# Moving the attention-probability and first-layer-norm transposes from TensorE to VectorE 32×32 block transposes with a DRAM hop

A Trainium2 kernel in Tile, reviewed for correctness before it was run.

## The reference

~~~python
import math
import jax, jax.numpy as jnp
from jax import lax
import numpy as np
D_MODEL = 1024
BATCH = 1
SEQ = 256
DEPTH = 1
MEM_LEN = 256
POOL_WIDTH = D_MODEL // 2
POOL_WINDOWS = (2, 4, 8, 16)
POOL_GROUP = POOL_WIDTH // len(POOL_WINDOWS)
ATTN_WIDTH = D_MODEL - POOL_WIDTH
ATTN_HEAD_DIM = 64
ATTN_HEADS = ATTN_WIDTH // ATTN_HEAD_DIM
IN_WIDTH = POOL_WIDTH + 3 * ATTN_WIDTH
MOBA_BLOCK = 256
MOBA_TOPK = 3
Q_CHUNK = 16
XATTN_HEADS = 4
XATTN_HEAD_DIM = D_MODEL // XATTN_HEADS
D_FF = -(-8 * D_MODEL // (3 * 256)) * 256
DEEPNORM_ALPHA = (2.0 * DEPTH) ** 0.25
DEEPNORM_BETA = (8.0 * DEPTH) ** -0.25
LN_EPS = 1e-5
kernel_name = "hymba_pool_moba_deepnorm_layer"
def layer_norm(x, g, b):
    xf = x.astype(jnp.float32)
    mu = jnp.mean(xf, axis=-1, keepdims=True)
    var = jnp.mean(jnp.square(xf - mu), axis=-1, keepdims=True)
    return ((xf - mu) * lax.rsqrt(var + LN_EPS) * g + b).astype(x.dtype)
def multiscale_pool(u, w_pool, pool_scale):
    B_, S_, _ = u.shape
    uf = u.astype(jnp.float32)
    cs = jnp.pad(jnp.cumsum(uf, axis=1), ((0, 0), (1, 0), (0, 0)))
    t = jnp.arange(S_)
    groups = []
    for g, w in enumerate(POOL_WINDOWS):
        sl = slice(g * POOL_GROUP, (g + 1) * POOL_GROUP)
        c_hi = cs[:, 1:, sl]
        c_lo = jnp.pad(cs[:, :S_ + 1 - w, sl], ((0, 0), (w - 1, 0), (0, 0)))
        count = jnp.minimum(t + 1, w).astype(jnp.float32)[None, :, None]
        groups.append((c_hi - c_lo) / count - uf[..., sl])
    pooled = jnp.stack(groups, axis=2)
    mixed = jnp.einsum('bsgc,gcd->bsgd', pooled, w_pool.astype(jnp.float32))
    return (mixed.reshape(B_, S_, POOL_WIDTH) * pool_scale).astype(u.dtype)
def moba_attention(q, k, v):
    B_, S_, H, Dh = q.shape
    nb = -(-S_ // MOBA_BLOCK)
    s_pad = nb * MOBA_BLOCK
    pad = ((0, 0), (0, s_pad - S_), (0, 0), (0, 0))
    q, k, v = [jnp.pad(a, pad).transpose(0, 2, 1, 3) for a in (q, k, v)]
    kb = k.reshape(B_, H, nb, MOBA_BLOCK, Dh)
    vb = v.reshape(B_, H, nb, MOBA_BLOCK, Dh)
    k_mean = jnp.mean(kb.astype(jnp.float32), axis=3)
    topk = min(MOBA_TOPK, nb - 1)
    scale = ATTN_HEAD_DIM ** -0.5
    n_chunks = -(-S_ // Q_CHUNK)
    gather_blocks = jax.vmap(jax.vmap(lambda tab, ix: tab[ix]))
    def chunk_fn(ci):
        q0 = ci * Q_CHUNK
        blk = q0 // MOBA_BLOCK
        qc = lax.dynamic_slice_in_dim(q, q0, Q_CHUNK, axis=2)
        k_own = lax.dynamic_slice_in_dim(k, blk * MOBA_BLOCK, MOBA_BLOCK, axis=2)
        v_own = lax.dynamic_slice_in_dim(v, blk * MOBA_BLOCK, MOBA_BLOCK, axis=2)
        qpos = q0 + jnp.arange(Q_CHUNK)
        kpos = blk * MOBA_BLOCK + jnp.arange(MOBA_BLOCK)
        s_own = jnp.einsum('bhqd,bhkd->bhqk', qc, k_own,
                           preferred_element_type=jnp.float32) * scale
        s_own = jnp.where(kpos[None, :] <= qpos[:, None], s_own, -jnp.inf)
        if topk > 0:
            gate = jnp.einsum('bhqd,bhnd->bhqn', qc.astype(jnp.float32), k_mean)
            gate = jnp.where(jnp.arange(nb) < blk, gate, -jnp.inf)
            _, idx = lax.top_k(gate, topk)
            valid = idx < blk
            k_sel = gather_blocks(kb, idx)
            v_sel = gather_blocks(vb, idx)
            s_sel = jnp.einsum('bhqd,bhqnkd->bhqnk', qc, k_sel,
                               preferred_element_type=jnp.float32) * scale
            s_sel = jnp.where(valid[..., None], s_sel, -jnp.inf)
            s_sel = s_sel.reshape(B_, H, Q_CHUNK, topk * MOBA_BLOCK)
            p = jax.nn.softmax(jnp.concatenate([s_sel, s_own], axis=-1), axis=-1)
            p_sel = p[..., :topk * MOBA_BLOCK].reshape(B_, H, Q_CHUNK, topk, MOBA_BLOCK)
            p_own = p[..., topk * MOBA_BLOCK:]
            o = (jnp.einsum('bhqnk,bhqnkd->bhqd', p_sel.astype(v.dtype), v_sel,
                            preferred_element_type=jnp.float32)
                 + jnp.einsum('bhqk,bhkd->bhqd', p_own.astype(v.dtype), v_own,
                              preferred_element_type=jnp.float32))
        else:
            p_own = jax.nn.softmax(s_own, axis=-1)
            o = jnp.einsum('bhqk,bhkd->bhqd', p_own.astype(v.dtype), v_own,
                           preferred_element_type=jnp.float32)
        return o.astype(q.dtype)
    out = lax.map(chunk_fn, jnp.arange(n_chunks))
    out = out.transpose(1, 0, 3, 2, 4).reshape(B_, n_chunks * Q_CHUNK, H, Dh)
    return out[:, :S_]
def memory_cross_attention(h, mem, w_xq, w_xkv, w_xo):
    B_, S_, D = h.shape
    M = mem.shape[1]
    q = (h @ w_xq).reshape(B_, S_, XATTN_HEADS, XATTN_HEAD_DIM)
    kv = mem @ w_xkv
    k = kv[..., :D].reshape(B_, M, XATTN_HEADS, XATTN_HEAD_DIM)
    v = kv[..., D:].reshape(B_, M, XATTN_HEADS, XATTN_HEAD_DIM)
    s = jnp.einsum('bshd,bmhd->bhsm', q, k,
                   preferred_element_type=jnp.float32) * (XATTN_HEAD_DIM ** -0.5)
    p = jax.nn.softmax(s, axis=-1)
    o = jnp.einsum('bhsm,bmhd->bshd', p.astype(v.dtype), v).reshape(B_, S_, D)
    return o @ w_xo
def swiglu(h, w_gate, w_up, w_down):
    return (jax.nn.silu(h @ w_gate) * (h @ w_up)) @ w_down
def setup_inputs(seed: int = 0) -> dict:
    key = jax.random.key(seed)
    ks = jax.random.split(key, 20)
    f32 = jnp.float32
    nrm = lambda k, shape, s: jax.random.normal(k, shape, f32) * s
    L, D = DEPTH, D_MODEL
    return {
        "x": nrm(ks[0], (BATCH, SEQ, D), 1.0),
        "mem": nrm(ks[1], (BATCH, MEM_LEN, D), 1.0),
        "w_in": nrm(ks[2], (L, D, IN_WIDTH), D ** -0.5),
        "w_pool": nrm(ks[3], (L, len(POOL_WINDOWS), POOL_GROUP, POOL_GROUP), POOL_GROUP ** -0.5),
        "pool_scale": 1.0 + nrm(ks[4], (L, POOL_WIDTH), 0.02),
        "w_out": nrm(ks[5], (L, D, D), D ** -0.5 * DEEPNORM_BETA),
        "ln1_g": 1.0 + nrm(ks[6], (L, D), 0.02),
        "ln1_b": nrm(ks[7], (L, D), 0.02),
        "w_xq": nrm(ks[8], (L, D, D), D ** -0.5),
        "w_xkv": nrm(ks[9], (L, D, 2 * D), D ** -0.5),
        "w_xo": nrm(ks[10], (L, D, D), D ** -0.5 * DEEPNORM_BETA),
        "ln2_g": 1.0 + nrm(ks[11], (L, D), 0.02),
        "ln2_b": nrm(ks[12], (L, D), 0.02),
        "w_gate": nrm(ks[13], (L, D, D_FF), D ** -0.5),
        "w_up": nrm(ks[14], (L, D, D_FF), D ** -0.5),
        "w_down": nrm(ks[15], (L, D_FF, D), D_FF ** -0.5 * DEEPNORM_BETA),
        "ln3_g": 1.0 + nrm(ks[16], (L, D), 0.02),
        "ln3_b": nrm(ks[17], (L, D), 0.02),
    }
def reference(x, mem, w_in, w_pool, pool_scale, w_out, ln1_g, ln1_b, w_xq, w_xkv, w_xo,
              ln2_g, ln2_b, w_gate, w_up, w_down, ln3_g, ln3_b):
    B_, S_, _ = x.shape
    h = x
    for l in range(DEPTH):
        z = h @ w_in[l]
        u = z[..., :POOL_WIDTH]
        q = z[..., POOL_WIDTH:POOL_WIDTH + ATTN_WIDTH].reshape(B_, S_, ATTN_HEADS, ATTN_HEAD_DIM)
        k = z[..., POOL_WIDTH + ATTN_WIDTH:POOL_WIDTH + 2 * ATTN_WIDTH].reshape(B_, S_, ATTN_HEADS, ATTN_HEAD_DIM)
        v = z[..., POOL_WIDTH + 2 * ATTN_WIDTH:].reshape(B_, S_, ATTN_HEADS, ATTN_HEAD_DIM)
        pool_out = multiscale_pool(u, w_pool[l], pool_scale[l])
        attn_out = moba_attention(q, k, v).reshape(B_, S_, ATTN_WIDTH)
        mix = jnp.concatenate([pool_out, attn_out], axis=-1) @ w_out[l]
        h = layer_norm(DEEPNORM_ALPHA * h + mix, ln1_g[l], ln1_b[l])
        h = layer_norm(DEEPNORM_ALPHA * h + memory_cross_attention(h, mem, w_xq[l], w_xkv[l], w_xo[l]),
                       ln2_g[l], ln2_b[l])
        h = layer_norm(DEEPNORM_ALPHA * h + swiglu(h, w_gate[l], w_up[l], w_down[l]),
                       ln3_g[l], ln3_b[l])
    return h
_drawn_inputs = setup_inputs
def setup_inputs(seed=0):
    import zlib
    import numpy as np
    out = dict(_drawn_inputs(seed))
    spreads = {}
    factors = {'pool_scale': 8.0,
     'ln1_b': 2.761,
     'ln2_g': 2.728,
     'ln2_b': 2.769,
     'ln3_g': 2.861,
     'ln3_b': 2.874}
    for name, (base, spread) in spreads.items():
        noise = np.random.default_rng([zlib.crc32(name.encode()), seed]).standard_normal(out[name].shape)
        drawn = base * np.exp(spread * noise) if base else spread * noise
        out[name] = __import__('jax').numpy.asarray(drawn.astype(out[name].dtype))
    for name, factor in factors.items():
        out[name] = (out[name] * factor).astype(out[name].dtype)
    return out
~~~

## The kernel before

This version passed the check below.

~~~python
from contextlib import ExitStack
import concourse.bass as bass
import concourse.tile as tile
from concourse import mybir
from concourse.masks import make_identity
from concourse._compat import with_exitstack
F32 = mybir.dt.float32
F32R = mybir.dt.float32r
AF = mybir.ActivationFunctionType
OP = mybir.AluOpType
AX = mybir.AxisListType
P = 128
D = 1024
S = 256
T = S // P
KD = D // P
CW = 256
HD = 64
XH = 4
DFF = 2816
FB = DFF // P
NFC = DFF // CW
WINDOWS = (2, 4, 8, 16)
PADW = 16
ALPHA = 2.0 ** 0.25
EPS = 1e-5
NEG = -3.0e38
RAW_BUFS, W_BUFS, AHEAD = 7, 8, 8
A8_BUFS = 9
PR_BUFS = 6
BUSY = 9
def r32(t):
    return t.bitcast(F32)
class Stream:
    def __init__(self, nc, pool):
        self.nc, self.pool = nc, pool
        self.src, self.raws, self.tiles, self.homes = [], [], [], []
        self.loads, self.splits = {}, {}
        self.used, self.held = 0, True
        self.pace, self.asked = 1, 0
        self.cuts = {}
    def add(self, src, parts=2):
        n = src.shape[1] // parts
        first = len(self.src)
        self.src += [src[:, i * n:(i + 1) * n, :] for i in range(parts)]
        return range(first, len(self.src))
    def before(self, number, load):
        self.loads.setdefault(number, []).append(load)
    def before_split(self, number, split):
        self.splits.setdefault(number, []).append(split)
    def fetch(self, upto, queue):
        while len(self.raws) < min(upto, len(self.src)):
            i = len(self.raws)
            for load in self.loads.pop(i, []):
                load()
            src = self.src[i]
            if i < len(self.homes):
                raw = self.homes[i]
            else:
                raw = self.pool.tile(list(src.shape), F32, tag="raw", name=f"w{i}r", bufs=RAW_BUFS)
            for n, s in enumerate(self.parts(i)):
                (queue[n] if isinstance(queue, tuple) else queue).dma_start(raw[:, :, s], src[:, :, s])
            self.raws.append(raw)
    def parts(self, i):
        return self.cuts.get(i, [slice(0, self.src[i].shape[2])])
    def prepare(self, upto, eng=None):
        nc = self.nc
        while len(self.tiles) < min(upto, len(self.src)):
            i = len(self.tiles)
            src = self.src[i]
            for split in self.splits.pop(i, []):
                split()
            self.fetch(i + 1, nc.sync)
            raw = self.raws[i]
            hi = self.pool.tile(list(src.shape), F32R, tag="hi", name=f"w{i}h")
            lo = self.pool.tile(list(src.shape), F32R, tag="lo", name=f"w{i}l")
            for s in self.parts(i):
                nc.scalar.copy(hi[:, :, s], raw[:, :, s])
            (eng or nc.vector).tensor_sub(lo, raw, r32(hi))
            self.tiles.append((hi, lo))
            self.fetch(max(i + 1, len(self.homes)) + RAW_BUFS, nc.sync)
    def get(self, numbers, k):
        n = self.src[numbers[0]].shape[1]
        self.prepare(numbers[k // n] + 1)
        self.asked += 1
        if not self.held and self.asked % self.pace == 0:
            self.prepare(min(self.used + AHEAD, len(self.tiles) + 1))
        hi, lo = self.tiles[numbers[k // n]]
        return hi[:, k % n, :], lo[:, k % n, :]
    def rows(self, numbers):
        return sum(self.src[i].shape[1] for i in numbers)
    def done(self, numbers, k):
        n = self.src[numbers[0]].shape[1]
        if k % n == n - 1:
            self.used += 1
@with_exitstack
def decoder_layer(
    ctx: ExitStack, tc: tile.TileContext, x, x_t, mem_t, w_qkv, w_u, w_pool, pool_scale, w_out,
    ln1_g, ln1_b, w_xq, w_xk, w_xkv, w_xo, ln2_g, ln2_b, w_gu, w_down, ln3_g, ln3_b, out,
):
    nc = tc.nc
    cp = ctx.enter_context(tc.tile_pool(name="const", bufs=1))
    wp = ctx.enter_context(tc.tile_pool(name="weights", bufs=W_BUFS))
    ap = ctx.enter_context(tc.tile_pool(name="acts", bufs=A8_BUFS))
    sp = ctx.enter_context(tc.tile_pool(name="small", bufs=3))
    pa = ctx.enter_context(tc.tile_pool(name="pacc", bufs=4, space=bass.MemoryType.PSUM))
    pb = ctx.enter_context(tc.tile_pool(name="pmisc", bufs=4, space=bass.MemoryType.PSUM))
    ctx.enter_context(tc.manual_schedule())
    early = ctx.enter_context(ExitStack())
    ep = early.enter_context(tc.tile_pool(name="early", bufs=1))
    def a8(name, dt=F32):
        return ap.tile([P, KD, S], dt, tag="a8", name=name)
    def bank(name):
        return pb.tile([P, 512], F32, tag="b", name=name)
    def accbank(name):
        return pa.tile([P, 512], F32, tag="acc", name=name)
    ws = Stream(nc, wp)
    def cols(w, c):
        return ws.add(w[c])
    def rows(w, k0, c0, nk=1, width=D):
        return ws.add(w[k0 * P:(k0 + nk) * P, c0:c0 + width].rearrange("(k p) n -> p k n", p=P), 1)
    def block(w, at, shape):
        j, n = shape
        return w[at:at + P * j * n].rearrange("(p j n) -> p j n", p=P, j=j)
    c_qk = []
    for k in range(KD):
        if k < 3:
            first = [ws.add(block(w_qkv, (2 * k + j) * P * 512, (1, 512)), 1)[0] for j in range(2)]
            c_qk.append(range(first[0], first[1] + 1))
        else:
            c_qk.append(ws.add(block(w_qkv, k * P * 1024, (2, 512)), 1))
    c_v = [ws.add(block(w_qkv, (KD + i) * P * 1024, (2, 512)), 1) for i in range(KD // 2)]
    ws.cuts[0] = [slice(0, 128), slice(128, 256), slice(256, 512)]
    c_u = [cols(w_u, c) for c in range(2)]
    c_xk = [cols(w_xk, c) for c in range(4)]
    c_mix = [rows(w_out, k, 0) for k in range(KD)]
    c_xv = [rows(w_xkv, k, D) for k in range(KD)]
    c_xq = [cols(w_xq, c) for c in range(4)]
    c_xo = [rows(w_xo, k, 0) for k in range(KD)]
    c_gu = [ws.add(w_gu[c], 4) for c in range(NFC)]
    c_dn = [rows(w_down, k, 0) for k in range(FB)]
    xt = ap.tile([P, T, D], F32, tag="a8", name="xt")
    xT = (a8("xTh", F32R), a8("xTl", F32R))
    mT = (a8("mTh", F32R), a8("mTl", F32R))
    def load_x():
        nc.sync.dma_start(xt, x.rearrange("(t p) d -> p t d", p=P))
    xr = a8("xr")
    home = [ap.tile([P, 4, 512], F32, tag="a8", name=f"wr{i}") for i in range(2)]
    ws.homes = [home[0][:, n:n + 1, :] for n in range(4)]
    ws.homes += [home[1][:, 0:1, :], home[1][:, 1:2, :], home[1][:, 2:4, :]]
    def load_xt(k, n=2):
        nc.sync.dma_start(xr[:, k:k + n, :], block(x_t, k * P * S, (n, S)))
    def split_xt(k, n=2):
        split(xT[0][:, k:k + n, :], xT[1][:, k:k + n, :], xr[:, k:k + n, :])
    mr = []
    def load_mem():
        mr.append(a8("mr"))
        nc.sync.dma_start(mr[0], mem_t)
    def split_mem(k):
        split(mT[0][:, k:k + 4, :], mT[1][:, k:k + 4, :], mr[0][:, k:k + 4, :])
    wpl = ep.tile([P, 4, P], F32, name="wpl")
    psc = ep.tile([P, 4], F32, name="psc")
    def load_pool():
        nc.sync.dma_start(wpl, w_pool)
        nc.sync.dma_start(psc, pool_scale)
    gb = {}
    def load_norm(tag, i, v):
        def load():
            gb[tag, i] = nmp.tile([P, D], F32, tag=tag, name=f"{tag}{i}")
            nc.sync.dma_start(gb[tag, i], v[None, :].to_broadcast([P, D]))
        return load
    ws.before(c_v[3][0], load_mem)
    ws.before(c_xk[1][0], load_pool)
    ws.before(c_mix[0][0], load_x)
    ws.before(c_xq[2][0], load_norm("g", 2, ln2_g))
    ws.before(c_xo[0][0], load_norm("b", 2, ln2_b))
    ws.before(c_dn[4][0], load_norm("g", 3, ln3_g))
    ws.before(c_dn[6][0], load_norm("b", 3, ln3_b))
    ident = cp.tile([P, P], F32, name="ident")
    make_identity(nc, ident)
    tri = ep.tile([P, S], F32, name="tri")
    nc.gpsimd.memset(tri, 0.0)
    nc.gpsimd.affine_select(
        out=tri[:, P:], in_=tri[:, P:], compare_op=OP.is_ge, fill=NEG, base=0,
        pattern=[[-1, P]], channel_multiplier=1,
    )
    cnt = ep.tile([P, PADW], F32, name="cnt")
    nc.gpsimd.iota(cnt, pattern=[[1, PADW]], base=1, channel_multiplier=0,
                   allow_small_or_imprecise_dtypes=True)
    mhalf = cp.tile([P, 1], F32, name="mhalf")
    nc.gpsimd.memset(mhalf, -0.5)
    upad = ep.tile([P, 4, PADW + S], F32, name="upad")
    nc.gpsimd.memset(upad[:, :, :PADW], 0.0)
    fac = ep.tile([P, 4, PADW], F32, name="fac")
    def three(ps, w, y, start, stop, part=False):
        (wa, wb), (ya, yb) = w, y
        nc.tensor.matmul(ps, wa, ya, start=start, stop=False, skip_group_check=part)
        nc.tensor.matmul(ps, wa, yb, start=False, stop=False, skip_group_check=part)
        nc.tensor.matmul(ps, wb, ya, start=False, stop=stop, skip_group_check=part)
    def pair(hl, *ix):
        return hl[0][ix], hl[1][ix]
    ALL = slice(None)
    def proj_t(pss, numbers, yT):
        for k in range(KD):
            hi, lo = ws.get(numbers, k)
            y_hi, y_lo = pair(yT, ALL, k)
            for f in range(2):
                s = slice(f * P, (f + 1) * P)
                for n, (w, y) in enumerate(((hi, y_hi), (hi, y_lo), (lo, y_hi))):
                    nc.tensor.matmul(pss[f], w[:, s], y, start=k == 0 and f == 0 and n == 0,
                                     stop=k == KD - 1 and n == 2, skip_group_check=True)
                if f == 1:
                    ws.done(numbers, k)
                yield
    def proj_n(pss, numbers, yT, last=True):
        for k in range(KD):
            for t, ps in pss.items():
                three(ps, pair(yT, ALL, k, slice(t * P, (t + 1) * P)), ws.get(numbers, k), k == 0, k == KD - 1)
            if last:
                ws.done(numbers, k)
            yield
    def proj_rows(acc, chunks, get, pieces, first, last, free, again=False):
        last_k = sum(ws.rows(numbers) for numbers in chunks) - 1
        k0 = 0
        for numbers in chunks:
            nk = ws.rows(numbers)
            for t in sorted({piece[0] for piece in pieces}):
                for j in range(nk):
                    k = k0 + j
                    y = pair(get(k), ALL, slice(t * P, (t + 1) * P))
                    hi, lo = ws.get(numbers, j)
                    for piece in pieces:
                        if piece[0] == t:
                            s = slice(*piece[1:])
                            three(acc[piece], y, (hi[:, s], lo[:, s]), first and k == 0, last and k == last_k,
                                  again)
                    if free and t == pieces[-1][0]:
                        ws.done(numbers, j)
                    yield
            k0 += nk
    def run(gen, n=None):
        while n is None or n > 0:
            if next(gen, gen) is gen:
                return False
            n = None if n is None else n - 1
        return True
    def split(h, l, ps):
        nc.scalar.copy(h, ps)
        nc.vector.tensor_sub(l, ps, r32(h))
    def split_scaled(h, l, ps, scale):
        nc.scalar.mul(h, ps, scale)
        nc.vector.scalar_tensor_tensor(l, ps, scale, r32(h), op0=OP.mult, op1=OP.subtract)
    def transpose_tok(dst, tok, t, k0):
        ps = bank("tp")
        for k in range(4):
            nc.tensor.transpose(ps[:, k * P:(k + 1) * P], tok[:, (k0 + k) * P:(k0 + k + 1) * P], ident)
        ts = slice(t * P, (t + 1) * P)
        split(dst[0][:, k0:k0 + 4, ts], dst[1][:, k0:k0 + 4, ts], ps.rearrange("p (k t) -> p k t", k=4))
    qkT = a8("qkT")
    qT, kT = qkT[:, 0:4, :], qkT[:, 4:8, :]
    def keep_busy(n):
        ps = bank("busy")
        spark = nc.const_aps.tensor(0.0, [P, P], F32)
        for _ in range(n):
            nc.tensor.matmul(ps[:, :P], spark, spark, start=True, stop=True)
    qk = [accbank(f"pqk{i}").rearrange("p (f t) -> p f t", f=2) for i in range(4)]
    def keep_qk(i):
        dst = qkT[:, 2 * i:2 * i + 2, :]
        if i == 0:
            nc.scalar.mul(dst, qk[i], HD ** -0.5)
        elif i == 1:
            nc.vector.tensor_scalar(dst, qk[i], HD ** -0.5, None, op0=OP.mult)
        elif i == 2:
            nc.scalar.copy(dst, qk[i])
        else:
            nc.vector.tensor_copy(dst, qk[i])
    def product_qk(k):
        x_hi, x_lo = pair(xT, ALL, k)
        for j in range(2):
            hi, lo = ws.get(c_qk[k], j)
            halves = (2 * j, 2 * j + 1)
            order = [(i, f, hi, y) for i in halves for f in range(2) for y in (x_hi, x_lo)]
            if k == j == 0:
                order = [(i, f, hi, y) for i in halves for y in (x_hi, x_lo) for f in range(2)]
            order += [(i, f, lo, x_hi) for i in halves for f in range(2)]
            for i, f, w, y in order:
                c = 2 * (i % 2) + f
                nc.tensor.matmul(qk[i][:, f, :], w[:, c * P:(c + 1) * P], y,
                                 start=k == 0 and f == 0 and w is hi and y is x_hi,
                                 stop=k == KD - 1 and w is lo, skip_group_check=True)
                if k == KD - 1 and w is lo and f == 1:
                    keep_qk(i)
            ws.done(c_qk[k], j)
    keep_busy(BUSY)
    for k in range(2, KD, 2):
        ws.before_split(c_qk[k][0], lambda k=k: split_xt(k))
    load_xt(0, 1)
    ws.fetch(1, (nc.scalar, nc.scalar, nc.sync))
    ws.fetch(2, nc.sync)
    load_xt(1, 1)
    ws.fetch(4, nc.sync)
    load_xt(2)
    ws.fetch(7, nc.sync)
    load_xt(4)
    ws.fetch(9, nc.sync)
    load_xt(6)
    for g, w in enumerate(WINDOWS):
        nc.vector.tensor_scalar(fac[:, g, :], cnt, float(w), 1.0 / w, op0=OP.min, op1=OP.mult)
    nc.vector.reciprocal(fac, fac)
    nc.vector.tensor_copy(xT[0][:, 0, :], xr[:, 0, :])
    nc.vector.tensor_sub(xT[1][:, 0, :], xr[:, 0, :], r32(xT[0][:, 0, :]))
    ws.prepare(2)
    split_xt(1, 1)
    ws.held = False
    for k in range(KD):
        ws.held = k >= 6
        product_qk(k)
    ws.held = False
    def exps(dst, src, mx, sign=1.0):
        sm = sp.tile([P, 2], F32, name="sm", bufs=6)
        for j in range(2):
            nc.scalar.activation(dst[:, j, :], src[:, j, :], AF.Exp, bias=mx[:, j:j + 1], scale=sign,
                                 accum_out=sm[:, j:j + 1])
        return sm
    def scaled(dst, sm):
        nc.vector.reciprocal(sm, sm)
        for j in range(2):
            nc.vector.tensor_scalar(dst[:, j, :], dst[:, j, :], sm[:, j:j + 1], None, op0=OP.mult)
    def negmax(src):
        mx = sp.tile([P, 2], F32, name="mx", bufs=6)
        nc.vector.tensor_reduce(mx, src, op=OP.max, axis=AX.X, negate=True)
        return mx
    probs = {}
    def scores(hq, t):
        w = (t + 1) * P
        pss = [bank(f"ps{j}").rearrange("p (h s) -> p h s", h=2) for j in range(2)]
        for h in range(2):
            for j in range(2):
                hs = slice(j * HD, (j + 1) * HD)
                hp = 2 * hq + h
                nc.tensor.matmul(pss[j][:, h, :w], qT[hs, hp, t * P:(t + 1) * P], kT[hs, hp, :w],
                                 start=True, stop=True)
        todo = []
        for j in range(2):
            pr = sp.tile([P, 2, S], F32, name="pr", bufs=PR_BUFS)[:, :, :w]
            mx = sp.tile([P, 2], F32, name="mx", bufs=6)
            for h in range(2):
                nc.vector.tensor_tensor_reduce(pr[:, h, :], pss[j][:, h, :w], tri[:, S - w:], -1.0, -NEG,
                                               op0=OP.add, op1=OP.min, accum_out=mx[:, h:h + 1])
            todo.append((pr, exps(pr, pr, mx, -1.0)))
            probs[hq, t, j] = pr
        for pr, sm in todo:
            scaled(pr, sm)
    cT = (a8("cTh", F32R), a8("cTl", F32R))
    pts = {}
    def probs_t(hp):
        p0 = bank("pt0").rearrange("p (j t) -> p j t", j=2)
        p1 = bank("pt1")[:, :S].rearrange("p (j t) -> p j t", j=2)
        for j in range(2):
            q0, q1 = probs[hp // 2, 0, j][:, hp % 2], probs[hp // 2, 1, j][:, hp % 2]
            nc.tensor.transpose(p0[:, j, :P], q0[:, :P], ident)
            nc.tensor.transpose(p0[:, j, P:], q1[:, :P], ident)
            nc.tensor.transpose(p1[:, j, :], q1[:, P:], ident)
        sb = sp.tile([P, 2, 512], F32, name="sb", tag="pair", bufs=3)
        s0, s1 = sb[:, :, :S], sb[:, :, S:S + P]
        nc.vector.tensor_copy(s0, p0)
        nc.scalar.copy(s1, p1)
        pts[hp] = s0, s1
    vt = sp.tile([P, T, 512], F32, name="vt", tag="pair", bufs=3)
    def attend(hp):
        s0, s1 = pts[hp]
        po = bank("po")
        for j in range(2):
            hs = slice(j * HD, (j + 1) * HD)
            vs = slice((2 * hp + j) * HD, (2 * hp + j + 1) * HD)
            nc.tensor.matmul(po[hs, :S], vt[:, 0, vs], s0[:, j, :], start=True, stop=False)
            nc.tensor.matmul(po[hs, P:S], vt[:, 1, vs], s1[:, j, :], start=False, stop=True)
        split(cT[0][:, 4 + hp, :], cT[1][:, 4 + hp, :], po[:, :S])
    sums = {}
    def windows(g):
        w = WINDOWS[g]
        cur, n = upad[:, g, :], 1
        while n < w:
            nxt = ep.tile([P, PADW + S], F32, name="win", bufs=4)
            nc.gpsimd.tensor_add(nxt[:, 2 * n - 1:], cur[:, 2 * n - 1:], cur[:, n - 1:PADW + S - n])
            cur, n = nxt, 2 * n
        nc.gpsimd.tensor_mul(cur[:, PADW:2 * PADW], cur[:, PADW:2 * PADW], fac[:, g, :])
        sums[g] = cur
    def pool_diff(g):
        pl = upad[:, g, PADW:]
        nc.vector.scalar_tensor_tensor(pl, sums[g][:, PADW:], 1.0 / WINDOWS[g], pl, op0=OP.mult, op1=OP.subtract)
    def mix_pool(g):
        pm = bank("pm")
        nc.tensor.matmul(pm[:, :S], wpl[:, g, :], upad[:, g, PADW:], start=True, stop=True)
        nc.scalar.activation(cT[0][:, g, :], pm[:, :S], AF.Copy, bias=0.0, scale=psc[:, g:g + 1])
        nc.vector.scalar_tensor_tensor(cT[1][:, g, :], pm[:, :S], psc[:, g:g + 1],
                                       r32(cT[0][:, g, :]), op0=OP.mult, op1=OP.subtract)
    def do_v():
        pieces = [(t, 0, 512) for t in range(T)]
        acc = {piece: accbank("pv") for piece in pieces}
        yield from proj_rows(acc, c_v, lambda k: (xT[0][:, k], xT[1][:, k]), pieces, True, True, True)
        for piece in pieces:
            nc.scalar.copy(vt[:, piece[0], :], acc[piece])
    def do_u():
        for c in range(2):
            ps = accbank("pu").rearrange("p (f t) -> p f t", f=2)
            yield from proj_t([ps[:, f, :] for f in range(2)], c_u[c], xT)
            nc.scalar.copy(upad[:, 2 * c:2 * c + 2, PADW:], ps)
            for f in range(2):
                windows(2 * c + f)
    xkT = (a8("xkTh", F32R), a8("xkTl", F32R))
    def do_xk():
        for c in range(4):
            ps = accbank("pxk").rearrange("p (f t) -> p f t", f=2)
            yield from proj_t([ps[:, f, :] for f in range(2)], c_xk[c], mT)
            split(xkT[0][:, 2 * c:2 * c + 2, :], xkT[1][:, 2 * c:2 * c + 2, :], ps)
    v, u, xk = do_v(), do_u(), do_xk()
    ws.pace = 3
    run(v, 2)
    scores(0, 0)
    run(v, 4)
    scores(0, 1)
    run(v)
    run(u, 4)
    probs_t(0)
    run(u, 6)
    scores(1, 0)
    probs_t(1)
    run(u, 6)
    attend(0)
    split_mem(0)
    run(u, 6)
    scores(1, 1)
    attend(1)
    split_mem(4)
    pool_diff(0)
    pool_diff(1)
    run(u)
    run(xk, 12)
    probs_t(2)
    mix_pool(0)
    run(xk, 8)
    probs_t(3)
    mix_pool(1)
    pool_diff(2)
    run(xk, 8)
    attend(2)
    mix_pool(2)
    pool_diff(3)
    ws.pace = 2
    run(xk, 8)
    attend(3)
    mix_pool(3)
    run(xk)
    ws.pace = 1
    early.close()
    nmp = ctx.enter_context(tc.tile_pool(name="norm", bufs=1))
    class Norm:
        def __init__(self, i, tok, dst=None):
            self.i, self.tok = i, tok
            self.r = nmp.tile([P, D], F32, name="r", bufs=2)
            self.dst = self.r if dst is None else dst
            self.st = sp.tile([P, 4, 6], F32, name="st")
            self.n = 0
        def add(self, c0, c1, acc):
            self.sum(c0, c1, acc)
            self.measure(c0, c1)
        def sum(self, c0, c1, acc):
            s = slice(c0, c1)
            nc.vector.scalar_tensor_tensor(self.r[:, s], self.tok[:, s], ALPHA, acc, op0=OP.mult, op1=OP.add)
        def measure(self, c0, c1):
            nc.vector.bn_stats(self.st[:, self.n, :], self.r[:, c0:c1])
            self.n += 1
        def stats(self):
            self.mv = sp.tile([P, 2], F32, name="mv")
            nc.vector.bn_aggr(self.mv, self.st[:, :self.n, :])
            self.rs = sp.tile([P, 1], F32, name="rs")
            nc.vector.tensor_scalar(self.rs, self.mv[:, 1:2], EPS, None, op0=OP.add)
            nc.gpsimd.tensor_tensor(self.rs, self.rs, mhalf, op=OP.pow)
        def centre(self, c0, c1, r=None):
            s = slice(c0, c1)
            r = self.r[:, s] if r is None else r
            nc.vector.scalar_tensor_tensor(r, r, self.mv[:, 0:1], gb["g", self.i][:, s],
                                           op0=OP.subtract, op1=OP.mult)
        def scale(self, c0, c1, r=None):
            s = slice(c0, c1)
            r = self.r[:, s] if r is None else r
            nc.vector.scalar_tensor_tensor(self.dst[:, s], r, self.rs, gb["b", self.i][:, s],
                                           op0=OP.mult, op1=OP.add)
        def finish(self):
            self.stats()
            for half in HALVES:
                self.centre(*half)
            for half in HALVES:
                self.scale(*half)
    HALVES = ((0, 512), (512, D))
    PIECES = tuple((t, *half) for t in range(T) for half in HALVES)
    def project(chunks, get, held, pieces=PIECES):
        acc = {piece: accbank("acc") for piece in PIECES}
        if pieces != PIECES:
            (*_, (_, _, c), _), last = pieces, PIECES[-1]
            acc[pieces[-2]], acc[pieces[-1]] = acc[last][:, :c - last[1]], bank("acc")[:, :last[2] - c]
        head, rest = chunks[:-held], chunks[-held:]
        done = sum(ws.rows(numbers) for numbers in head)
        if head:
            yield from proj_rows(acc, head, get, PIECES, True, pieces != PIECES, True)
        ws.prepare(ws.used + AHEAD)
        ws.prepare(ws.used + W_BUFS, nc.gpsimd)
        ws.held = True
        for piece in pieces:
            yield from proj_rows(acc, rest, lambda k: get(done + k), [piece], not head or piece[1] % 512 != 0, True,
                                 piece == pieces[-1], bool(head) and pieces != PIECES)
            yield piece, acc[last] if pieces != PIECES and piece == pieces[-2] else acc[piece]
    def until(gen):
        for got in gen:
            if got is not None:
                return got
    load_norm("g", 1, ln1_g)()
    load_norm("b", 1, ln1_b)()
    h1 = ap.tile([P, T, D], F32, tag="a8", name="h1")
    mix = project(c_mix, lambda k: (cT[0][:, k], cT[1][:, k]), 4)
    for t in range(T):
        norm = Norm(1, xt[:, t, :], h1[:, t, :])
        for half in HALVES:
            norm.add(*half, until(mix)[1])
        norm.finish()
    run(mix)
    ws.held = False
    h1T = (a8("h1Th", F32R), a8("h1Tl", F32R))
    xv = [ap.tile([P, T, D], F32R, tag="a8", name=f"xv{i}") for i in range(2)]
    def do_xv():
        acc = {piece: accbank("xv") for piece in PIECES}
        yield from proj_rows(acc, c_xv, lambda k: (mT[0][:, k], mT[1][:, k]),
                             PIECES, True, True, True)
        for t, c0, c1 in PIECES:
            split(xv[0][:, t, c0:c1], xv[1][:, t, c0:c1], acc[t, c0, c1])
    gv = do_xv()
    run(gv, 8)
    for t in range(T):
        for k0 in (0, 4):
            transpose_tok(h1T, h1[:, t, :], t, k0)
            run(gv, 2)
    run(gv)
    oT = (a8("oTh", F32R), a8("oTl", F32R))
    xqT, xpr, xpt = {}, {}, {}
    def do_xq(h):
        ps = (bank if h == 0 else accbank)("pxq").rearrange("p (f t) -> p f t", f=2)
        yield from proj_t([ps[:, f, :] for f in range(2)], c_xq[h], h1T)
        xqT[h] = [sp.tile([P, 2, S], F32R, name=f"xq{i}", tag="pr", bufs=PR_BUFS) for i in range(2)]
        split_scaled(*xqT[h], ps, 256 ** -0.5)
    def xscores(h):
        ps = bank("xs").rearrange("p (t s) -> p t s", t=2)
        for t in range(T):
            for kk in range(2):
                three(ps[:, t, :], pair(xqT[h], ALL, kk, slice(t * P, (t + 1) * P)), pair(xkT, ALL, 2 * h + kk),
                      kk == 0, kk == 1)
        pr = sp.tile([P, 2, S], F32, name="xpr", tag="pr", bufs=PR_BUFS)
        scaled(pr, exps(pr, ps, negmax(ps)))
        xpr[h] = pr
    def xprobs_t(h):
        pp = bank("xpt").rearrange("p (s t) -> p s t", s=2)
        for s in range(2):
            for t in range(T):
                nc.tensor.transpose(pp[:, s, t * P:(t + 1) * P], xpr[h][:, t, s * P:(s + 1) * P], ident)
        st = sp.tile([P, 2, 2, S], F32R, name="xst", tag="pair", bufs=3)
        xpt[h] = st[:, 0], st[:, 1]
        split(*xpt[h], pp)
    def xattend(h):
        po = bank("xo").rearrange("p (d t) -> p d t", d=2)
        for dd in range(2):
            for s in range(2):
                c = h * 256 + dd * P
                three(po[:, dd, :], pair(xv, ALL, s, slice(c, c + P)), pair(xpt[h], ALL, s), s == 0, s == 1)
        split(oT[0][:, 2 * h:2 * h + 2, :], oT[1][:, 2 * h:2 * h + 2, :], po)
    xq = [do_xq(h) for h in range(XH)]
    run(xq[0])
    run(xq[1], 5)
    xscores(0)
    run(xq[1])
    run(xq[2], 5)
    xscores(1)
    run(xq[2], 6)
    xprobs_t(0)
    run(xq[2])
    run(xq[3], 6)
    xscores(2)
    xattend(0)
    run(xq[3], 6)
    xprobs_t(1)
    run(xq[3])
    h2 = ap.tile([P, T, D], F32, tag="a8", name="h2")
    xo = project(c_xo, lambda k: (oT[0][:, k], oT[1][:, k]), 4)
    xattend(1)
    xprobs_t(2)
    run(xo, 3)
    xscores(3)
    xattend(2)
    run(xo, 3)
    xprobs_t(3)
    run(xo, 2)
    xattend(3)
    h2T = (a8("h2Th", F32R), a8("h2Tl", F32R))
    gT = [(a8(f"gTh{i}", F32R), a8(f"gTl{i}", F32R)) for i in range(3)]
    norm = Norm(2, h1[:, 0, :], h2[:, 0, :])
    for half in HALVES:
        norm.add(*half, until(xo)[1])
    norm.finish()
    norm = Norm(2, h1[:, 1, :], h2[:, 1, :])
    acc0 = until(xo)[1]
    warm = sp.tile([P, 1], F32, name="warm", bufs=1)
    nc.scalar.activation(warm, mhalf, AF.Silu, bias=0.0, scale=1.0)
    run(xo, 3)
    norm.add(*HALVES[0], acc0)
    transpose_tok(h2T, h2[:, 0, :], 0, 0)
    acc1 = until(xo)[1]
    transpose_tok(h2T, h2[:, 0, :], 0, 4)
    norm.add(*HALVES[1], acc1)
    norm.finish()
    run(xo)
    def gated(c, t, ps):
        sg = sgs[c][:, t, :]
        nc.scalar.activation(sg, ps[:, :CW], AF.Silu, bias=0.0, scale=1.0)
        nc.vector.tensor_mul(sg, sg, ps[:, CW:])
    def gated_t(c):
        pt = bank("pgt").rearrange("p (f t) -> p f t", f=2)
        for t in range(T):
            for f in range(2):
                nc.tensor.transpose(pt[:, f, t * P:(t + 1) * P], sgs[c][:, t, f * P:(f + 1) * P], ident)
        i, f = divmod(2 * c, KD)
        split(gT[i][0][:, f:f + 2, :], gT[i][1][:, f:f + 2, :], pt)
    sgs = [sp.tile([P, T, CW], F32, name="sg", tag="pr", bufs=PR_BUFS)]
    first = [accbank("pg") for t in range(T)]
    gu0 = proj_n({0: first[0]}, c_gu[0], h2T, False)
    run(gu0, 7)
    transpose_tok(h2T, h2[:, 1, :], 1, 0)
    run(gu0)
    gated(0, 0, first[0])
    transpose_tok(h2T, h2[:, 1, :], 1, 4)
    ws.held = False
    run(proj_n({1: first[1]}, c_gu[0], h2T))
    gated(0, 1, first[1])
    for c in range(1, NFC):
        sgs.append(sp.tile([P, T, CW], F32, name="sg", tag="pr", bufs=PR_BUFS))
        pss = {t: accbank("pg") for t in range(T)}
        gu = proj_n(pss, c_gu[c], h2T)
        run(gu, 3)
        if c % 2 == 0:
            gated_t(c - 2)
            gated_t(c - 1)
        run(gu)
        for t in range(T):
            gated(c, t, pss[t])
    def store(t, y, c0, c1, queue=nc.sync):
        queue.dma_start(out[t * P:(t + 1) * P, c0:c1], y[:, c0:c1])
    pieces = PIECES[:3] + ((1, 512, 768), (1, 768, D))
    dn = project(c_dn, lambda k: (gT[k // KD][0][:, k % KD], gT[k // KD][1][:, k % KD]), 6, pieces)
    run(dn, 4)
    gated_t(NFC - 1)
    def finish(norm, t, at=None):
        norm.stats()
        norm.centre(0, 512, at)
        norm.centre(512, D)
        norm.scale(0, 512, at)
        store(t, norm.r, 0, 512)
        norm.scale(512, 768)
        store(t, norm.r, 512, 768, nc.scalar)
        norm.scale(768, D)
        store(t, norm.r, 768, D)
    norm = Norm(3, h2[:, 0, :])
    for half in HALVES:
        acc = until(dn)[1]
        for c in (0, 256):
            norm.add(half[0] + c, half[0] + c + 256, acc[:, c:c + 256])
    finish(norm, 0)
    def in_bank(norm, acc, c0, c1):
        nc.vector.scalar_tensor_tensor(acc, norm.tok[:, c0:c1], ALPHA, acc, op0=OP.mult, op1=OP.add)
        nc.vector.bn_stats(norm.st[:, norm.n, :], acc)
        norm.n += 1
    norm = Norm(3, h2[:, 1, :])
    left = until(dn)[1]
    for c in (0, 256):
        in_bank(norm, left[:, c:c + 256], c, c + 256)
    right = until(dn)[1]
    norm.sum(768, D, right[:, 256:])
    norm.add(512, 768, right[:, :256])
    last = until(dn)[1]
    nc.vector.tensor_add(norm.r[:, 768:], norm.r[:, 768:], last)
    norm.measure(768, D)
    finish(norm, 1, left)
    run(dn)
_INS = ["x", "x_t", "mem_t", "w_qkv", "w_u", "w_pool", "pool_scale", "w_out", "ln1_g", "ln1_b", "w_xq", "w_xk",
        "w_xkv", "w_xo", "ln2_g", "ln2_b", "w_gu", "w_down", "ln3_g", "ln3_b"]
def kernel(**inputs):
    import numpy as np
    import concourse.bacc as bacc
    from concourse.bass_utils import run_bass_kernel_spmd
    nc = bacc.Bacc("TRN2", target_bir_lowering=False, num_devices=1)
    arrays, args = {}, []
    given = {name: np.asarray(a).reshape(np.shape(a)[1:]) for name, a in inputs.items()}
    def transposed(a):
        return a.reshape(S, KD, P).transpose(2, 1, 0)
    def chunks(w):
        return w.reshape(KD, P, -1, CW).transpose(2, 1, 0, 3)
    given["w_pool"] = given["w_pool"].transpose(1, 0, 2)
    given["pool_scale"] = given["pool_scale"].reshape(4, P).T
    def blocks(a, groups):
        a = a.reshape(-1, P, a.shape[1])
        return np.concatenate([a[g].transpose(1, 0, 2).ravel() for g in groups])
    w_in, pairs = given["w_in"], [[k, k + 1] for k in range(0, KD, 2)]
    given["x_t"] = blocks(given["x"].T, [[0], [1]] + pairs[1:])
    given["mem_t"] = transposed(given["mem"])
    first = w_in[:3 * P, 512:1536].reshape(3, P, 2, 512).transpose(0, 2, 1, 3)
    given["w_qkv"] = np.concatenate([first.ravel(), w_in[3 * P:, 512:1536].ravel(), blocks(w_in[:, 1536:], pairs)])
    given["w_u"], given["w_xk"] = chunks(given["w_in"][:, :512]), chunks(given["w_xkv"][:, :D])
    given["w_xq"] = chunks(given["w_xq"])
    given["w_gu"] = np.concatenate([chunks(given["w_gate"]), chunks(given["w_up"])], axis=3)
    for name in _INS:
        a = np.ascontiguousarray(given[name])
        arrays[f"in_{name}"] = a
        args.append(nc.dram_tensor(f"in_{name}", a.shape, mybir.dt.from_np(a.dtype), kind="ExternalInput").ap())
    args.append(nc.dram_tensor("out_0", (S, D), F32, kind="ExternalOutput").ap())
    with tile.TileContext(nc) as tc:
        decoder_layer(tc, *args)
    r = run_bass_kernel_spmd(nc, [arrays], core_ids=[0])
    return r.results[0]["out_0"].reshape(1, S, D)
~~~

## The change

The change takes most 128×128 transposes of softmax probabilities and of h1 off TensorE and out of PSUM. VectorE transposes each 32×32 block, one DMA writes the result to a DRAM tile, and four DMAs read it back with the partition-block index exchanged for the free-block index, so that the blocks land in full transposed position. The calls are split into out, in and split stages and spread between projection matmuls to hide DMA latency. The last two cross-attention heads keep the TensorE path, because no time is left there to hide the hop.

~~~diff
--- before.py
+++ after.py
@@ -104,8 +104,9 @@
     ap = ctx.enter_context(tc.tile_pool(name="acts", bufs=A8_BUFS))
     sp = ctx.enter_context(tc.tile_pool(name="small", bufs=3))
     pa = ctx.enter_context(tc.tile_pool(name="pacc", bufs=4, space=bass.MemoryType.PSUM))
     pb = ctx.enter_context(tc.tile_pool(name="pmisc", bufs=4, space=bass.MemoryType.PSUM))
+    hp = ctx.enter_context(tc.tile_pool(name="hop", bufs=3, space=bass.MemoryType.DRAM))
     ctx.enter_context(tc.manual_schedule())
     early = ctx.enter_context(ExitStack())
     ep = early.enter_context(tc.tile_pool(name="early", bufs=1))
     def a8(name, dt=F32):
@@ -255,8 +256,24 @@
         for k in range(4):
             nc.tensor.transpose(ps[:, k * P:(k + 1) * P], tok[:, (k0 + k) * P:(k0 + k + 1) * P], ident)
         ts = slice(t * P, (t + 1) * P)
         split(dst[0][:, k0:k0 + 4, ts], dst[1][:, k0:k0 + 4, ts], ps.rearrange("p (k t) -> p k t", k=4))
+    def turned(blocks, n, name):
+        st = sp.tile([P, 4, n, 32], F32, name=f"{name}s", tag="pair", bufs=3)
+        for at, src in blocks:
+            m = src.shape[1]
+            nc.vector.transpose(st[:, :, at:at + m, :].rearrange("p j m b -> p m j b"),
+                                src.rearrange("p m (j b) -> p m j b", b=32))
+        via = hp.tile([P, 4, n * 32], F32, name=f"{name}d")
+        nc.sync.dma_start(via, st.rearrange("p j m b -> p j (m b)"))
+        return via
+    def landed(via, n, name, raw=None):
+        if raw is None:
+            raw = sp.tile([P, 4, n, 32], F32, name=f"{name}r", tag="pair", bufs=3)
+        for j in range(4):
+            nc.sync.dma_start(raw[32 * j:32 * (j + 1)].rearrange("p i m b -> p i (m b)"),
+                              via[:, j, :].rearrange("(i a) r -> a i r", i=4))
+        return raw
     qkT = a8("qkT")
     qT, kT = qkT[:, 0:4, :], qkT[:, 4:8, :]
     def keep_busy(n):
         ps = bank("busy")
@@ -352,30 +369,32 @@
         for pr, sm in todo:
             scaled(pr, sm)
     cT = (a8("cTh", F32R), a8("cTl", F32R))
     pts = {}
-    def probs_t(hp):
-        p0 = bank("pt0").rearrange("p (j t) -> p j t", j=2)
-        p1 = bank("pt1")[:, :S].rearrange("p (j t) -> p j t", j=2)
+    turns, homes = {}, {}
+    def probs_out(hp):
+        blocks = []
         for j in range(2):
-            q0, q1 = probs[hp // 2, 0, j][:, hp % 2], probs[hp // 2, 1, j][:, hp % 2]
-            nc.tensor.transpose(p0[:, j, :P], q0[:, :P], ident)
-            nc.tensor.transpose(p0[:, j, P:], q1[:, :P], ident)
-            nc.tensor.transpose(p1[:, j, :], q1[:, P:], ident)
-        sb = sp.tile([P, 2, 512], F32, name="sb", tag="pair", bufs=3)
-        s0, s1 = sb[:, :, :S], sb[:, :, S:S + P]
-        nc.vector.tensor_copy(s0, p0)
-        nc.scalar.copy(s1, p1)
-        pts[hp] = s0, s1
+            for t in range(T):
+                pr = probs[hp // 2, t, j][:, hp % 2]
+                blocks.append((3 * j + t, pr.rearrange("p (m c) -> p m c", c=P)))
+        turns[hp] = turned(blocks, 6, "p")
+    def probs_in(hp):
+        if hp % 2 == 0:
+            homes[hp // 2] = ap.tile([P, 2, KD * P], F32, tag="a8", name=f"pt{hp // 2}")
+        raw = homes[hp // 2][:, hp % 2, :4 * 6 * 32].rearrange("p (i m b) -> p i m b", i=4, m=6)
+        raw = landed(turns[hp], 6, "p", raw).rearrange("p i m b -> p m i b")
+        pts[hp] = [(raw[:, 3 * j:3 * j + 2], raw[:, 3 * j + 2]) for j in range(2)]
     vt = sp.tile([P, T, 512], F32, name="vt", tag="pair", bufs=3)
     def attend(hp):
-        s0, s1 = pts[hp]
         po = bank("po")
         for j in range(2):
             hs = slice(j * HD, (j + 1) * HD)
             vs = slice((2 * hp + j) * HD, (2 * hp + j + 1) * HD)
-            nc.tensor.matmul(po[hs, :S], vt[:, 0, vs], s0[:, j, :], start=True, stop=False)
-            nc.tensor.matmul(po[hs, P:S], vt[:, 1, vs], s1[:, j, :], start=False, stop=True)
+            s0, s1 = pts[hp][j]
+            out = po[hs, :S].rearrange("p (t i b) -> p t i b", t=T, i=4)
+            nc.tensor.matmul(out, vt[:, 0, vs], s0, start=True, stop=False)
+            nc.tensor.matmul(out[:, 1], vt[:, 1, vs], s1, start=False, stop=True)
         split(cT[0][:, 4 + hp, :], cT[1][:, 4 + hp, :], po[:, :S])
     sums = {}
     def windows(g):
         w = WINDOWS[g]
@@ -420,36 +439,40 @@
     scores(0, 0)
     run(v, 4)
     scores(0, 1)
     run(v)
-    run(u, 4)
-    probs_t(0)
+    probs_out(0)
     run(u, 6)
     scores(1, 0)
-    probs_t(1)
-    run(u, 6)
+    probs_in(0)
+    probs_out(1)
+    run(u, 10)
+    scores(1, 1)
+    probs_in(1)
+    split_mem(0)
+    run(u, 8)
     attend(0)
-    split_mem(0)
-    run(u, 6)
-    scores(1, 1)
-    attend(1)
-    split_mem(4)
     pool_diff(0)
     pool_diff(1)
+    run(u, 4)
+    probs_out(2)
+    split_mem(4)
     run(u)
+    attend(1)
     run(xk, 12)
-    probs_t(2)
+    probs_in(2)
+    probs_out(3)
     mix_pool(0)
     run(xk, 8)
-    probs_t(3)
     mix_pool(1)
     pool_diff(2)
+    probs_in(3)
     run(xk, 8)
     attend(2)
     mix_pool(2)
     pool_diff(3)
     ws.pace = 2
-    run(xk, 8)
+    run(xk, 10)
     attend(3)
     mix_pool(3)
     run(xk)
     ws.pace = 1
@@ -533,14 +556,31 @@
         yield from proj_rows(acc, c_xv, lambda k: (mT[0][:, k], mT[1][:, k]),
                              PIECES, True, True, True)
         for t, c0, c1 in PIECES:
             split(xv[0][:, t, c0:c1], xv[1][:, t, c0:c1], acc[t, c0, c1])
+    def h1_out(t):
+        via[t] = turned([(0, h1[:, t, :].rearrange("p (k b) -> p k b", k=KD))], KD, "h")
+    def h1_in(t):
+        via[t] = landed(via[t], KD, "h")
+    def h1_split(t):
+        raw = via[t].rearrange("p i k b -> p k i b")
+        for k0 in (0, 4):
+            h, l = [h[:, k0:k0 + 4, t * P:(t + 1) * P].rearrange("p k (i b) -> p k i b", i=4) for h in h1T]
+            split(h, l, raw[:, k0:k0 + 4])
+    via = {}
     gv = do_xv()
-    run(gv, 8)
-    for t in range(T):
-        for k0 in (0, 4):
-            transpose_tok(h1T, h1[:, t, :], t, k0)
-            run(gv, 2)
+    run(gv, 1)
+    h1_out(0)
+    run(gv, 3)
+    h1_in(0)
+    run(gv, 2)
+    h1_out(1)
+    run(gv, 2)
+    h1_split(0)
+    run(gv, 1)
+    h1_in(1)
+    run(gv, 3)
+    h1_split(1)
     run(gv)
     oT = (a8("oTh", F32R), a8("oTl", F32R))
     xqT, xpr, xpt = {}, {}, {}
     def do_xq(h):
@@ -553,16 +593,26 @@
         for t in range(T):
             for kk in range(2):
                 three(ps[:, t, :], pair(xqT[h], ALL, kk, slice(t * P, (t + 1) * P)), pair(xkT, ALL, 2 * h + kk),
                       kk == 0, kk == 1)
-        pr = sp.tile([P, 2, S], F32, name="xpr", tag="pr", bufs=PR_BUFS)
-        scaled(pr, exps(pr, ps, negmax(ps)))
+        pr = sp.tile([P, 2, T, P], F32, name="xpr", tag="pr", bufs=PR_BUFS)
+        by_t = pr.rearrange("p s t b -> p t s b")
+        scaled(by_t, exps(by_t, ps.rearrange("p t (s b) -> p t s b", s=2), negmax(ps)))
         xpr[h] = pr
-    def xprobs_t(h):
+    def xprobs_out(h):
+        via[h] = turned([(0, xpr[h].rearrange("p s t b -> p (s t) b"))], 4, "x")
+    def xprobs_in(h):
+        via[h] = landed(via[h], 4, "x")
+    def xprobs_split(h):
+        raw = via[h].rearrange("p i m b -> p m i b")
+        st = sp.tile([P, 2, 2, S], F32R, name="xst", tag="pair", bufs=3)
+        xpt[h] = st[:, 0], st[:, 1]
+        split(*[x.rearrange("p s (t i b) -> p (s t) i b", t=T, i=4) for x in xpt[h]], raw)
+    def xprobs_pe(h):
         pp = bank("xpt").rearrange("p (s t) -> p s t", s=2)
         for s in range(2):
             for t in range(T):
-                nc.tensor.transpose(pp[:, s, t * P:(t + 1) * P], xpr[h][:, t, s * P:(s + 1) * P], ident)
+                nc.tensor.transpose(pp[:, s, t * P:(t + 1) * P], xpr[h][:, s, t, :], ident)
         st = sp.tile([P, 2, 2, S], F32R, name="xst", tag="pair", bufs=3)
         xpt[h] = st[:, 0], st[:, 1]
         split(*xpt[h], pp)
     def xattend(h):
@@ -576,28 +626,32 @@
     run(xq[0])
     run(xq[1], 5)
     xscores(0)
     run(xq[1])
+    xprobs_out(0)
     run(xq[2], 5)
     xscores(1)
-    run(xq[2], 6)
-    xprobs_t(0)
+    run(xq[2], 3)
+    xprobs_in(0)
     run(xq[2])
-    run(xq[3], 6)
+    xprobs_out(1)
+    run(xq[3], 5)
+    xprobs_split(0)
     xscores(2)
+    xprobs_in(1)
+    run(xq[3], 1)
     xattend(0)
-    run(xq[3], 6)
-    xprobs_t(1)
     run(xq[3])
     h2 = ap.tile([P, T, D], F32, tag="a8", name="h2")
     xo = project(c_xo, lambda k: (oT[0][:, k], oT[1][:, k]), 4)
-    xattend(1)
-    xprobs_t(2)
+    xprobs_split(1)
+    xprobs_pe(2)
     run(xo, 3)
     xscores(3)
+    xattend(1)
     xattend(2)
     run(xo, 3)
-    xprobs_t(3)
+    xprobs_pe(3)
     run(xo, 2)
     xattend(3)
     h2T = (a8("h2Th", F32R), a8("h2Tl", F32R))
     gT = [(a8(f"gTh{i}", F32R), a8(f"gTl{i}", F32R)) for i in range(3)]
~~~

## The check

The check is the build for the chip, then a run in the instruction-level simulator with its race detector on. The run must end, and the outputs must be finite and agree with the reference within bounds. The ways it can end:

A. it passes
B. a data race: two accesses to the same memory (SBUF, PSUM or DRAM) that nothing orders, a PSUM bank conflict among them
C. a semaphore race: a wait that different increments can meet, or an increment or clear that is not ordered with a wait and can change what the wait sees
D. deadlock or hang: instructions wait on each other for ever, whether the build finds the cycle, the simulator stops, or the run times out
E. NaN or inf turns up in an output or on the way
F. wrong values: finite, but they differ from the reference by more than the check allows
G. a read of memory that was never written or still holds another tile's data, or an access out of bounds
H. the build refuses the kernel: no space, an operand or instruction that the hardware rules do not allow, or a check of the builder such as low-precision accumulation
I. the chip stops the program with an error

## The review, before the run

**Layout of the hop (highest risk).** In `turned`, the block transpose gives `st[32i+x, j, m, y] = src[32i+y, m, 32j+x]`. `via` stores this unchanged. `landed` reads `via[:, j, :].rearrange("(i a) r -> a i r", i=4)` into partitions `32*j:32*(j+1)`. So `raw[32j+x, i, m, y] = src[32i+y, m, 32j+x]`, which is the full transpose with token 32i+y. The partition index is split only on the DRAM side, and every SBUF operand keeps partitions in dim 0.

**Self-attention.** `3 * j + t` places t=0 at 3j and the two key halves of t=1 at 3j+1 and 3j+2. All six blocks are written. `raw[:, 3*j:3*j+2]` is keys 0–127 for both query tiles, and `raw[:, 3*j+2]` is keys 128–255 for t=1. These match `vt[:, 0, vs]` into `out` and `vt[:, 1, vs]` into `out[:, 1]`. PSUM columns and start flags are as before. The moving operand has three free dimensions and N=256.

**h1 and cross-attention.** `h1_split` writes token `t*P+32i+b` of every k, over both t and both `k0`. `xpr` is now `[s, t, b]`. `by_t` restores t-major order for `exps` and `scaled`, m=(s,t) merges cleanly, and `xprobs_pe` indexes `[:, s, t, :]` consistently. Each `accum_out` now sums a `[P,2,128]` view, and the engine accumulator runs over the whole free extent.

**Slots, tag "a8" (9).** The tightest point lies between `attend(0)` and `split_mem(4)`. Live tiles there are xTh, xTl, mr, pt0, mTh, mTl, cTh, cTl and possibly xt, which makes exactly 9. `qkT` is finished because `scores(1, 1)` now precedes `split_mem(0)`. pt0 ends at `attend(1)`, before xk starts. With pt1 the count is mT 2, cT 2, xt, pt1 and xkT 2, which is 8. Later stages keep their former peak of 9.

**Slots, tag "pair" (3).**
- The largest tile is `[P,4,8,32]`, 4 KiB, the old size.
- With `vt` live, one `st` at a time is used.
- In the h1 stage raw0 and st1 coexist.
- In cross-attention at most two are live together.

**Slots, tag "pr" (6).** After `scores(1, 0)` six are live. `probs_out(1)` frees four before `scores(1, 1)`. Cross-attention peaks at three.

**DRAM tiles.** In code order at most one is live at a time. Tile tracks write to read through DMA completion. SP blocking costs time but makes no cycle, because every wait points backwards in program order.

**Generator counts.**
- `u` has advanced 24 steps before `pool_diff(0)`, and 17 are needed for `sums[0]` and `sums[1]`.
- The first `run(xo, 3)` reads only oT[0] and oT[1], written by `xattend(0)`.
- The second reads up to oT[2], after `xattend(1)`.
- The last two steps need oT[3], also ready.
- Weight consumption order, pace and held states are unchanged.

**Names.** `hp` as a parameter of `probs_out` or `attend`, or as a local in `scores`, does not shadow the pool inside `turned`. `out` in `attend` is local. `via` is refilled with DRAM tiles before each reuse.

**Dtypes and reads.** All hop data is F32 and copied exactly. F32R operands are still written by `split` through F32R views. Both SBUF inputs of `tensor_sub` start at partition 0, with three free dimensions. Nothing unwritten is read; the tail of each `pt` half beyond 768 elements is never touched.

**Least trusted place.** `nc.vector.transpose` is called with a permuted output, `"p j m b -> p m j b"`, on fp32. Each run of 32 elements is one block on both sides and there are three free dimensions, so the stream order is right. What remains is whether the builder takes such a pattern, and next to it the multi-dimensional `accum_out`.

Chances: A 78%, B 3%, C 1%, D 4%, E 1%, F 5%, G 2%, H 6%, I 0%.

Forecast: A

## The result

The version passed the check. It also gave the right result on a Trainium2 chip.

## Why

The new path holds because its index exchange is exact, each of its buffers fits its pool, and the shared DRAM tiles are ordered.

**The index exchange.** VectorE transposes only within 32×32 blocks, so `turned` leaves `st[32i+x, j, m, y] = src[32i+y, m, 32j+x]`. `landed` reads `via[:, j, :].rearrange("(i a) r -> a i r", i=4)` into `raw[32 * j:32 * (j + 1)]`. Partition 32j+a then holds source column 32j+a, at token 32i+b, which is the full transpose. The partition index is split on the DRAM side, and the SBUF side is always a contiguous range in dim 0. The Trainium skill, "SBUF — State Buffer", says a compute engine takes an operand's partitions from dim 0 alone, and that the DMA queues have their own form of the rule. By the skill's account of the chip, splitting partitions in a later SBUF dimension runs along one row and misplaces the data.

**The views that consume it.** `3 * j + t` puts the t=0 block at 3j and the two key halves of t=1 at 3j+1 and 3j+2. `raw[:, 3 * j:3 * j + 2]` and `raw[:, 3 * j + 2]` pick exactly the operands that `vt[:, 0, vs]` and `vt[:, 1, vs]` need. In cross-attention, `by_t = pr.rearrange("p s t b -> p t s b")` lets the softmax keep its per-token-tile statistics while memory is key-half major. Dropping that view in both calls would have stored the probabilities token-tile major, so that `xprobs_out` and `xprobs_pe` would exchange the (s=0, t=1) and (s=1, t=0) blocks and give finite wrong values (not run).

**The DRAM hop.** One DMA writes `via` and four DMAs read it, all on `nc.sync`. Sharing a queue does not order them. The Trainium skill, "DMA: Bandwidth & Descriptors", says a later DMA on the same engine and queue may read stale bytes, and that the completion semaphore is the ordering. `via` is a pool tile from `hp`, so its write and reads enter the dependency tracking. The race detector found nothing, and the chip result was right.

**The "a8" slots.** No slot is spare here. At `attend(0)` the tiles are xTh, xTl, mr, pt0, mTh, mTl, cTh and cTl, with xt if it is already loaded: nine against `A8_BUFS = 9`. It fits because `scores(1, 1)`, the last reader of `qkT`, now comes before `split_mem(0)` and `attend(0)`.

In the old order `attend(0)` and `split_mem(0)` preceded `scores(1, 1)`. Keeping that order with pt0 added would make ten with xt loaded. The waiter, the first write of a tile in `split_mem(0)`, would stand earlier in the code than the holder's last read in `scores(1, 1)`. The waiter would need a slot that only later code frees, which is a slot deadlock if that code waits for the waiter or stands behind it on the same engine (not run).

**The "pr" slots.** After `scores(1, 0)` six tiles are live against `PR_BUFS = 6`. `probs_out(1)` is the last reader of the four from head group 0, and it precedes `scores(1, 1)`, which needs two more. Were the two swapped, `scores(1, 1)` would stand first and wait on VectorE for tiles that `probs_out(1)`, behind it on the same engine, must read (not run).

**Step counts.** `pool_diff(0)` needs `windows(0)`, which `do_u` reaches on its 17th step; 6 + 10 + 8 = 24 have run. `run(xo, 3)` before `xattend(1)` touches only `oT` rows 0 and 1. `run(xo, 3)` after it reaches row 2, already written by `xattend(1)`.

**Unsettled.** The pass does not show that the permuted-output `nc.vector.transpose` is accepted for shapes other than these, nor whether the hop saves any time. No variant with a part left out was run.

## On a chip

The Trainium skill, "DMA: Bandwidth & Descriptors", says issue order on one queue does not ensure that the DRAM write has really landed before the four read-back DMAs start; the completion semaphore does. Here the version also gave the right result on a Trainium2 chip. Nothing shown says how many runs that was or how fast they were.

## The review in hindsight

The review was right. The deciding step was deriving `raw[32j+x, i, m, y] = src[32i+y, m, 32j+x]` from `turned` and `landed`, then matching it against the operands in `attend`, `h1_split` and `xprobs_split`. With the layout closed, the "a8" count of nine and the "pr" count of six removed the likeliest deadlocks.

It named the permuted fp32 `nc.vector.transpose` as the least trusted place. The build and both runs accepted it, as they did the multi-dimensional `accum_out`.

One step was thinner than the rest. "Later stages keep their former peak of 9" was asserted without a list of tiles. It can be closed by noting that the change adds no "a8" tile after pt1, whose last reader is `attend(3)`, and by listing the fullest set in the later code that the change reorders: xkT, h1T, xv and oT, two each, with h1, which makes nine at `xattend(0)`.

"every wait points backwards in program order" is likewise a conclusion that rests on the slot counts beside it, not a separate proof.

## What to carry to other kernels

When a transpose is built from 32×32 blocks and a DRAM round trip, write one index equation from source to final tile and check every consuming view against it. Split the partition index on the DRAM side only, and look for something that tracks the DRAM tile between the writing and the reading DMAs, since a shared queue does not order them. When a long-lived tile joins a full pool, list the live tiles at the tightest line and check that the last reader of a retiring tile comes earlier in the code than the first write that needs its slot.
